# A change to a kernel

A Trainium2 kernel in raw Bass. Each change is traced through the code before it is run; then its result is given, and at the end why.

## The inputs

From the reference program:

~~~python
D_MODEL = 2048
BATCH = 1
SEQ = 256
DEPTH = 2
CHUNK = 64
Q_BLOCK = 128
N_A = DEPTH // 2
N_B = DEPTH - N_A
PLE_DIM = 256
RMS_EPS = 1e-6
NEG_INF = -1e30
SB_HEAD_DIM = 128
SB_HEADS = D_MODEL // SB_HEAD_DIM
SB_WIDTH = SB_HEADS * SB_HEAD_DIM
QK_NOPE_DIM = 128
QK_ROPE_DIM = 64
V_HEAD_DIM = 128
MLA_HEADS = D_MODEL // V_HEAD_DIM
Q_LORA_RANK = D_MODEL // 4
KV_LORA_RANK = D_MODEL // 4
MLA_WIDTH = MLA_HEADS * V_HEAD_DIM
QK_HEAD_DIM = QK_NOPE_DIM + QK_ROPE_DIM
ROPE_THETA = 10000.0
DEPTH_2 = 1
MIX_WIDTH = D_MODEL
ATTN_WIDTH = MIX_WIDTH // 2
CONV_WIDTH = MIX_WIDTH - ATTN_WIDTH
N_HEADS = 8
HEAD_DIM = ATTN_WIDTH // N_HEADS
QK_DIM = HEAD_DIM // 2
CONV_K = 3
D_FF = ((8 * D_MODEL + 3 * 256 - 1) // (3 * 256)) * 256
N_BUCKETS = 32
MAX_DISTANCE = 128
NORM_EPS = 1e-6
SUBLN_EPS = 1e-5
IN_COLS = 3 * ATTN_WIDTH + 3 * CONV_WIDTH
_drawn_inputs = setup_inputs
def setup_inputs(seed=0):
    out = dict(first_inputs(seed))
    for name, value in second_inputs(seed + 1).items():
        if name != "x":
            out[name + "_2"] = value
    return out
def setup_inputs(seed=0):
    import zlib
    import numpy as np
    out = dict(_drawn_inputs(seed))
    spreads = {}
    factors = {'lambda_q2_2': 8.0,
     'lambda_k2_2': 8.0,
     'subln_gain_2': 31.068,
     'conv_norm_gain_2': 22.538,
     'norm_ffn_post_2': 2.675,
     'lambda_q1_2': 64.0,
     'lambda_k1_2': 8.0}
    for name, (base, spread) in spreads.items():
        noise = np.random.default_rng([zlib.crc32(name.encode()), seed]).standard_normal(out[name].shape)
        drawn = base * np.exp(spread * noise) if base else spread * noise
        out[name] = __import__('jax').numpy.asarray(drawn.astype(out[name].dtype))
    for name, factor in factors.items():
        out[name] = (out[name] * factor).astype(out[name].dtype)
    return out
~~~

## The kernel

This version passes the check below. Parts that the changes do not touch are left out, as marked.

~~~python
import math
from contextlib import ExitStack
import numpy as np
import concourse.bass as bass
from concourse import mybir
F32 = mybir.dt.float32
F32R = mybir.dt.float32r
BF16 = mybir.dt.bfloat16
ALU = mybir.AluOpType
ACT = mybir.ActivationFunctionType
AX = mybir.AxisListType
P = 128
S = 256
D = 2048
KD = D // P
ROWS = [("pre0", 16), ("pre1", 16), ("mixpre", 16), ("post0", 16), ("post1", 16), ("kv", 16), ("mixpost", 16),
        ("ffnpre", 16), ("ffnpost", 16), ("ckv", 4), ("cq", 4), ("cw0", 8), ("cw1", 8), ("cw2", 8), ("cn", 8),
        ("sub", 1)]
DFF = 5632
NRAW = 3
NSPL = 4
AHEAD = 4
CH = 1024
CONST = ["ident", "flip", "tri", "ones", "perm", "mask", "cos", "sin", "negones"]
CW = {"cos": 256, "sin": 256}
class Queue:
    def __init__(self, sem):
        self.sem, self.n, self.ops, self.seen = sem, 0, [], {}
    def wait(self, *tokens):
        for t in tokens:
            if t is None:
                continue
            if isinstance(t, list):
                self.wait(*t)
                continue
            sem, value = t
            if self.seen.get(sem, 0) < value:
                self.seen[sem] = value
                self.ops.append(lambda e, sem=sem, value=value: e.wait_ge(sem, value))
    def do(self, fn, *tokens, inc=True):
        self.wait(*tokens)
        if not inc:
            self.ops.append(fn)
            return None
        self.n += 1
        self.ops.append(lambda e: fn(e).then_inc(self.sem, 1))
        return (self.sem, self.n)
    def dma(self, fn, sem, value, *tokens):
        self.wait(*tokens)
        self.ops.append(lambda e: fn(e).then_inc(sem, 16))
        return (sem, value)
    def play(self, eng):
        for op in self.ops:
            op(eng)
def build(nc, a, cst, onehot, gains, lams, out, stop=None):
    ctx = ExitStack()
    with ctx:
        BASE = 16512
        pos = [BASE]
        def at(name, shape, dt, off):
            return nc.alloc_sbuf_tensor_at(name, shape, dt, offset=off)
        def sb(name, shape, dt=F32):
            n = int(np.prod(shape[1:])) * (2 if dt == BF16 else 4)
            t = at(name, shape, dt, pos[0])
            pos[0] += (n + 31) // 32 * 32
            return t
        xT = sb("xT", [P, KD, S])
        H = sb("H", [P, KD, 2 * S], F32R)
        R1 = pos[0]
        O = at("O", [P, KD, 2 * S], F32R, R1)
        SL = [R1 + 32768 + 18432 * s for s in range(2)]
        qT = [at(f"qT{s}", [P, 4, S], F32, SL[s]) for s in range(2)]
# ... lines 73 to 76 left out
        T = at("T", [P, KD, S], F32, SL[0])
        PP = at("PP", [P, KD, S], F32, SL[1])
        RAWL = at("RAWL", [P, 4, S], F32, SL[1])
        GC = at("GC", [P, 4, S], F32, SL[0] + 12288)
        CT = [at(f"CT{m}", [P, 4, S], F32, SL[1 - m] + 12288 * (1 - m)) for m in range(2)]
        XNAT = at("XNAT", [P, 2, D], F32, BASE + 16384)
        TNAT = at("TNAT", [P, 2, D], F32, BASE + 32768)
        ACTS = at("ACTS", [P, 24, 2 * S], F32R, R1)
        T2 = at("T2", [P, KD, S], F32, R1 + 49152)
        SG = at("SG", [P, 4, S], F32, R1 + 65536)
        XN = at("XN", [P, 2, D], F32, SL[0])
        YN = at("YN", [P, 2, D], F32, R1)
        GN = at("GN", [P, 2, P], F32, SL[1])
        OH = at("OH", [32, 384], F32, SL[1] + 1024)
        RB = at("RB", [32, 8], F32, SL[1] + 2560)
        MR = at("MR", [1, 384], F32, SL[1] + 2592)
        BV = at("BV", [8, 384], F32, SL[1] + 4128)
        LM = at("LM", [1, 4, 64], F32, SL[1] + 5664)
        LP = at("LP", [1, 2, 64], F32, SL[1] + 6688)
        LS = at("LS", [1, 8], F32, SL[1] + 7200)
        NG = at("NG", [P, 2, P], F32, SL[1] + 7232)
        pos[0] = R1 + 69632
        L1 = pos[0]
        CKV = sb("CKV", [P, 4, 2 * S], F32R)
        CQ = sb("CQ", [P, 4, 2 * S], F32R)
        RT = at("RT", [P, 8, S], F32, L1)
        KR = sb("KR", [P, S])
        PN = sb("PN", [P, 2, S])
        RAW = sb("RAW", [P, NRAW, CH])
        WH = sb("WH", [P, NSPL, CH], F32R)
        WL = sb("WL", [P, NSPL, CH], F32R)
        NCST = sum(CW.get(n, P) for n in CONST)
        CS = sb("CS", [P, NCST])
        C, off = {}, 0
# ... lines 111 to 115 left out
        GAIN = sb("GAIN", [P, 256])
        NLAM = sb("NLAM", [P, 3])
        TMP = [sb(f"TMP{i}", [P, 2, S]) for i in range(2)]
        SQ = sb("SQ", [P, 2, S])
        ACC = sb("ACC", [P, 2, S])
        RSX = sb("RSX", [P, S])
        RS = sb("RS", [P, S])
        RC = sb("RC", [P, 2])
        F1 = sb("F1", [P, 2, 384])
        F2 = sb("F2", [P, 2, 384])
        RV, RW = SQ[:, 0, :], SQ[:, 1, :]
        SM = sb("SM", [P, 16])
        TMPG = [sb(f"TMPG{i}", [P, 2, S]) for i in range(2)]
        if pos[0] > 229344:
            raise ValueError(f"SBUF over by {pos[0] - 229344}")
        ps = ctx.enter_context(nc.psum_tensor("ps", [P, 8, 512], F32))
        bvd = nc.dram_tensor("bvd", (8, 384), F32, kind="Internal").ap()
        def sem(name):
            return ctx.enter_context(nc.semaphore(name))
        s_pe, s_act, s_dve = sem("s_pe"), sem("s_act"), sem("s_dve")
# ... lines 136 to 138 left out
        def program(chunks_known):
            PE, AC, DV, SP, GP = Queue(s_pe), Queue(s_act), Queue(s_dve), Queue(None), Queue(None)
            chunks = []
            def V(fn, *t):
                return DV.do(fn, *t)
            def A(fn, *t):
                return AC.do(fn, *t)
            table = [None]
            def act(o, i, f, *t, **kw):
                need = 1 if f in (ACT.Exp, ACT.Ln) else 2 if f in (ACT.Silu, ACT.Sigmoid) else table[0]
                if need == 1 and table[0] != 1:
                    AC.do(lambda e: e.preload_act_table_set("natural_log_exp_and_others"), inc=False)
                table[0] = need
                return A(lambda e: e.activation(o, i, f, **kw), *t)
            def tt(o, x, y, op, *t):
                return V(lambda e: e.tensor_tensor(o, x, y, op), *t)
            def ts(o, x, s1, s2, op0, op1, *t):
                if op1 is None:
                    return V(lambda e: e.tensor_scalar(o, x, s1, None, op0), *t)
                return V(lambda e: e.tensor_scalar(o, x, s1, s2, op0, op1), *t)
            def stt(o, x, s, y, op0, op1, *t):
                return V(lambda e: e.scalar_tensor_tensor(out=o, in0=x, scalar=s, in1=y, op0=op0, op1=op1), *t)
            def mm(o, l, r, start=False, *t, inc=False):
                return PE.do(lambda e: e.matmul(o, l, r, start=start, stop=True, skip_group_check=True), *t, inc=inc)
            def tr(o, i, *t, inc=False):
                idn = C["ident"] if i.shape[0] == P else C["ident"][0:i.shape[0], 0:i.shape[0]]
                return PE.do(lambda e: e.transpose(o, i, idn), *t, inc=inc)
            small = [0]
            def load(dst, src, q=None, *t):
                i = small[0]
                small[0] += 1
                return (q or GP).dma(lambda e: e.dma_start(dst, src), s_in[i], 16, *t)
# ... lines 171 to 188 left out
            def split_chunk():
                i = split[0]
                if i >= len(chunks_known):
                    return
                split[0] += 1
                r, w, n = i % NRAW, i % NSPL, chunks_known[i][1]
                raw, hi, lo = RAW[:, r, 0:n], WH[:, w, 0:n], WL[:, w, 0:n]
                th = act(hi, raw, ACT.Copy, raw_tok[i], spl_free.get(i - NSPL))
                spl_tok[i] = tt(lo, raw, hi.bitcast(F32), ALU.subtract, th)
                raw_free[i] = [th, spl_tok[i]]
                load_chunk()
            def next_chunk(parts, n):
                i = len(chunks)
                chunks.append((parts, n))
                if chunks_known:
                    while split[0] <= min(i + AHEAD - 1, len(chunks_known) - 1):
                        split_chunk()
                return i
            bg = []
            fg = []
            def step(q):
                while q:
                    try:
                        next(q[0])
                        return
                    except StopIteration:
                        q.pop(0)
            def bgstep():
                step(bg)
            def drain():
                while bg:
                    step(bg)
            def at_once(q, gen, n=0):
                for _ in range(n):
                    next(gen)
                q.append(gen)
            def need(d, n):
                while n not in d:
                    step(fg)
                    if n not in d:
                        step(bg)
                return d[n]
            bank_free = {b: None for b in range(8)}
            ring = [0]
            def take(n):
                b = ring[0]
                ring[0] = (b + n) % 6
                return b
            def dense(src, c0, nt, kts, xs, xt, per=2, natural=False, view=None):
                nk = len(kts)
                b0 = take(2 if natural else (nt + 1) // 2 * 2)
                w = nt * P
                toks = []
                for ci in range(0, nk, per):
                    ks = kts[ci:ci + per]
                    if view:
                        parts = [p for j, k in enumerate(ks) for p in view(j, k)]
                    else:
                        parts = [(0, len(ks) * w, src[ks[0] * P:(ks[-1] + 1) * P, c0:c0 + w]
                                  .rearrange("(c p) n -> p c n", p=P))]
                    i = next_chunk(parts, len(ks) * w)
                    if chunks_known:
                        PE.wait(spl_tok[i])
                    hi = WH[:, i % NSPL, 0:len(ks) * w].rearrange("p (c n) -> p c n", n=w)
                    lo = WL[:, i % NSPL, 0:len(ks) * w].rearrange("p (c n) -> p c n", n=w)
                    last_chunk = ci + per >= nk
                    if natural:
                        if ci == 0:
                            PE.wait(bank_free[b0], bank_free[b0 + 1])
                        for j, k in enumerate(ks):
                            n = ci + j
                            PE.wait(xt(n))
                            for t in range(2):
                                xh = xs[:, n, t * P:(t + 1) * P]
                                xl = xs[:, n, S + t * P:S + (t + 1) * P]
                                o = ps[:, b0 + t, :]
                                mm(o, xh, hi[:, j, :], n == 0)
                                mm(o, xh, lo[:, j, :])
                                end = mm(o, xl, hi[:, j, :], inc=(t == 1 and j == len(ks) - 1))
                        if last_chunk:
                            toks.append((b0, end))
                    else:
                        for t in range(nt):
                            b = (b0 + t) % 6
                            if ci == 0:
                                PE.wait(bank_free[b])
                            for j, k in enumerate(ks):
                                n = ci + j
                                PE.wait(xt(n))
                                wh, wl = hi[:, j, t * P:(t + 1) * P], lo[:, j, t * P:(t + 1) * P]
                                mm(ps[:, b, :], wh, xs[:, n, :], n == 0)
                                fin = j == len(ks) - 1 and (t == nt - 1 or (last_chunk and t % 2 == 1))
                                end = mm(ps[:, b, S:2 * S], wl, xs[:, n, 0:S], inc=fin)
                            if last_chunk and (t % 2 == 1 or t == nt - 1):
                                toks.append((b - t % 2, end))
                    spl_free[i] = end
                    step(fg)
                    step(bg)
                return toks
            def halves(b, n=2):
                return ps[:, b:b + n, 0:S], ps[:, b:b + n, S:2 * S]
            def release(b, tok, n=2):
                for i in range(n):
                    bank_free[b + i] = tok
            def sum_pair(o, b, tok, *t, n=2):
                x, y = halves(b, n)
                r = act(o, y, ACT.Copy, tok, *t)
                r = tt(o, x, o, ALU.add, r)
                release(b, r, n)
                return r
            tmp_free = [None, None]
            tmp_at = [0]
            def tmp():
                i = tmp_at[0]
                tmp_at[0] = 1 - i
                return i, TMP[i]
            def bc(ap, n=2):
                return ap.unsqueeze(1).broadcast_to([P, n, ap.shape[-1]])
            def split_x(src, dst, k0, n, dep, *war):
                th = act(dst[:, k0:k0 + n, 0:S], src, ACT.Copy, dep, *war)
                return tt(dst[:, k0:k0 + n, S:2 * S], src, dst[:, k0:k0 + n, 0:S].bitcast(F32),
                          ALU.subtract, th)
            st = {"first": True, "acc": None, "accfree": None}
            sq_free, sq_open = [None], []
            def sq_add(src, dep, defer=False):
                if st["first"]:
                    st["acc"] = act(ACC[:, :, :], src, ACT.Square, dep, st["accfree"])
                    st["first"] = False
                    return st["acc"]
                flush()
                t = act(SQ[:, :, :], src, ACT.Square, dep, sq_free[0])
                def add():
                    st["acc"] = sq_free[0] = tt(ACC[:, :, :], ACC[:, :, :], SQ[:, :, :], ALU.add, t, st["acc"])
                sq_open.append(add)
                if not defer:
                    flush()
                return t
            def flush():
                if sq_open:
                    sq_open.pop()()
            chains = [0]
            def later(n, gen):
                while chains[0]:
                    yield
                for _ in range(n):
                    yield
                yield from gen
            def rstd(dim, eps, rs, done, cols=False):
                flush()
                PE.wait(bank_free[6], st["acc"])
                mm(ps[:, 6, 0:S], C["ones"], ACC[:, 0, :], True)
                t = mm(ps[:, 6, 0:S], C["ones"], ACC[:, 1, :], inc=True)
                st["accfree"], st["first"] = t, True
                t = ts(RV, ps[:, 6, 0:S], 1.0 / dim, eps, ALU.mult, ALU.add, t)
                bank_free[6] = t
                sq_free[0] = t = rsqrt(rs[:, :], RV, RW, t)
                if cols:
                    yield
                    yield
                    PE.wait(bank_free[7], t)
                    tr(ps[:, 7, 0:P], rs[:, 0:P])
                    t2 = tr(ps[:, 7, P:S], rs[:, P:S], inc=True)
                    t2 = V(lambda e: e.tensor_copy(RC[:, :], ps[:, 7, 0:S:P]), t2)
                    bank_free[7] = t2
                    t = [t, t2]
                done[0] = t
            def rstd_now(dim, eps, rs=None):
                drain()
                d = {}
                for _ in rstd(dim, eps, rs or RS, d):
                    pass
                return d[0]
            def rsqrt(o, v, w, dep):
                t = act(w, v, ACT.Ln, dep)
                t = act(o, w, ACT.Exp, t, scale=-0.5)
                t = stt(w, o, -0.5, o, ALU.mult, ALU.mult, t)
                t = tt(w, w, v, ALU.mult, t)
                return stt(o, w, 1.5, o, ALU.add, ALU.mult, t)
            def norm_to(src, g0, dst, n, r, *war):
                toks = {}
                for c in range(0, n, 2):
                    i, tm = tmp()
                    for j in range(2):
                        t = stt(tm[:, j, :], src[:, c + j, :], GAIN[:, g0 + c + j:g0 + c + j + 1], RS[:, :],
                                ALU.mult, ALU.mult, r, tmp_free[i])
                    t = split_x(tm[:, :, :], dst, c, 2, t, *war)
                    tmp_free[i] = t
                    toks[c] = toks[c + 1] = t
                return toks
            def gained(c, g0, dst, toks, dep, *war, defer=False):
                gs = [GAIN[:, g0 + c + j:g0 + c + j + 1] for j in range(2)]
                for j in range(2):
                    th = act(dst[:, c + j, 0:S], xT[:, c + j, :], ACT.Copy, dep, *war, scale=gs[j])
                def low():
                    for j in range(2):
                        t = stt(dst[:, c + j, S:2 * S], xT[:, c + j, :], gs[j], dst[:, c + j, 0:S].bitcast(F32),
                                ALU.mult, ALU.subtract, th)
                    toks[c] = toks[c + 1] = t
                if defer:
                    return low
                low()
            t_ident = load(CS[:, 0:P], cst[:, 0:P], SP)
            xr = a["x"].rearrange("a (t p) d -> p (a t) d", p=P)
            t_x = []
            for m in range(4):
                t_x.append(load(XN[:, :, 512 * m:512 * m + 512], xr[:, :, 512 * m:512 * m + 512], SP))
                if chunks_known and m < NRAW:
                    load_chunk()
            gcol = {n: sum(r for _, r in ROWS[:i]) for i, (n, r) in enumerate(ROWS)}
            nrow2 = sum(r for _, r in ROWS) - P
            t_g0 = load(GN[:, 0, :], gains[0:P, :], AC)
            t_cst = load(CS[:, P:NCST], cst[:, P:NCST], AC)
            t_neg = load(NG[:, :, :], cst[:, NCST:NCST + 2 * P].rearrange("p (a b) -> p a b", a=2), AC)
            t_p = load(PN[:, :, :], a["p"][0, 0].rearrange("(t p) d -> p t d", p=P))
            t_g = load(GN[0:nrow2, 1, :], gains[P:P + nrow2, :])
            t_oh = load(OH[:, :], onehot[0:32, :])
            t_mr = load(MR[:, :], onehot[32:33, :])
            t_rb = load(RB[:, :], a["rel_bias_2"])
            t_lm = load(LM[:, :, :], lams)
            PE.wait(t_ident, t_g0)
            t = tr(ps[:, 7, 0:P], GN[:, 0, :], inc=True)
            t_g0 = V(lambda e: e.tensor_copy(GAIN[:, 0:P], ps[:, 7, 0:P]), t)
            bank_free[7] = t_g0
            t_h = {}
            def x_in():
                for c in range(0, KD, 2):
                    b = 4 + c // 2 % 2
                    PE.wait(bank_free[b])
                    for j in range(2):
                        for t in range(2):
                            e_ = tr(ps[:, b, j * S + t * P:j * S + (t + 1) * P],
                                    XN[:, t, (c + j) * P:(c + j + 1) * P], t_x[c // 4], inc=(j == 1 and t == 1))
                    t_v = V(lambda e, b=b, c=c: e.tensor_copy(
                        xT[:, c:c + 2, :], ps[:, b, :].rearrange("p (j s) -> p j s", j=2)), e_)
                    bank_free[b] = t_v
                    gained(c, gcol["pre0"], H, t_h, [t_v, t_g0])
                    yield
                for c in range(0, KD, 2):
                    sq_add(xT[:, c:c + 2, :], None)
                    if c % 4 == 2:
                        yield
                t_h["sq"] = True
            at_once(fg, x_in(), 2)
            r_a, late = {}, {}
            def p_split(t_p, *war):
                PE.wait(bank_free[7], t_p, *war)
                for k in range(2):
                    for t in range(2):
                        e_ = tr(ps[:, 7, k * S + t * P:k * S + (t + 1) * P], PN[:, t, k * P:(k + 1) * P],
                                inc=(k == 1 and t == 1))
                i, tm = tmp()
                t = V(lambda e: e.tensor_copy(tm[:, :, :], ps[:, 7, :].rearrange("p (k s) -> p k s", k=2)),
                      e_, tmp_free[i])
                bank_free[7] = t
                t = split_x(tm[:, :, :], CQ, 0, 2, t, *war)
                tmp_free[i] = t
                return [e_, t]
            def setup_late():
                yield from rstd_first()
                PE.wait(bank_free[7], t_g)
                t = tr(ps[:, 7, 0:nrow2], GN[0:nrow2, 1, :], inc=True)
                t = V(lambda e: e.tensor_copy(GAIN[:, P:P + nrow2], ps[:, 7, 0:nrow2]), t)
                bank_free[7] = t
                s0 = gcol["sub"]
                ts(GAIN[:, s0:s0 + 1], GAIN[:, s0:s0 + 1], 0.8, None, ALU.mult, None, t)
                yield
                V(lambda e: e.tensor_copy(identb[:, :], C["ident"]), t_cst)
                for j in range(2):
                    V(lambda e, j=j: e.tensor_copy(negb[j][:, :], NG[:, j, :]), t_neg)
                yield
                PE.wait(bank_free[6], t_oh, t_rb, t_mr)
                mm(ps[0:8, 6, 0:384], RB[:, :], OH[:, :], True)
                t = mm(ps[0:8, 6, 0:384], C["ones"][0:1, 0:8], MR[:, :], inc=True)
# ... lines 462 to 476 left out
                yield
                PE.wait(bank_free[7], t)
                t = mm(ps[:, 7, 0:3], C["ones"][0:1, :], LS[:, 4:7], True, inc=True)
                t = V(lambda e: e.tensor_copy(NLAM[:, :], ps[:, 7, 0:3]), t)
# ... lines 481 to 484 left out
            def rstd_first():
                while "sq" not in t_h:
                    yield
                yield
                PE.wait(t_cst)
                yield from rstd(D, 1e-6, RSX, r_a, True)
# ... lines 491 to 495 left out
            def pv(slot, vi, nb, w_tok, fin):
                for j in range(nb):
                    PE.wait(w_tok, fin)
                    vc = (vi + j) * P
                    mm(ps[:, 6 + j, 0:S], Vn[slot][:, 0, vc:vc + P], F1[:, j, 0:S], True)
                    t = mm(ps[:, 6 + j, P:S], Vn[slot][:, 1, vc:vc + P], F1[:, j, S:384], inc=(j == nb - 1))
                f_free["F1"] = t
                slot_pe[slot] = t
                return t
            def gate_out(slot, gi_, h0, t, g_tok):
                i, tm = tmp()
                t = tt(tm[:, :, :], ps[:, 6:8, 0:S], gT[slot][:, gi_:gi_ + 2, :], ALU.mult, t, g_tok, tmp_free[i])
                release(6, t)
                t = split_x(tm[:, :, :], OB[0], h0, 2, t, o_war[0])
                tmp_free[i] = t
                o_tok[h0] = o_tok[h0 + 1] = t
            def attn_a(slot, h0, i0, toks):
                PE.wait(bank_free[6], bank_free[7], toks[0:2])
                for j in range(2):
                    q, k = qT[slot][:, i0 + j, :], kT[slot][:, i0 + j, :]
# ... lines 516 to 545 left out
                gate_out(slot, i0, h0, t, toks)
            def softmax(b0, n, scale, t, lam=None):
                V(lambda e: e.tensor_reduce(SM[:, 0:n], ps[:, b0:b0 + n, 0:P], AX.X, ALU.max), t, f_free["SM"])
                t = V(lambda e: e.tensor_reduce(SM[:, 2:2 + n], ps[:, b0:b0 + n, P:384], AX.X, ALU.max))
# ... lines 550 to 560 left out
            def turn(j, t):
                PE.wait(t)
                tr(ps[:, 6 + j, 0:P], F2[:, j, 0:P])
                tr(ps[:, 6 + j, P:S], F2[:, j, P:S])
                return tr(ps[:, 6 + j, S:384], F2[:, j, S:384], inc=True)
            def attn_b(slot, h0, i0, toks, kr_tok):
                PE.wait(bank_free[6], bank_free[7], toks[0:4], kr_tok)
                for j in range(2):
                    b, i = 6 + j, i0 + j
# ... lines 570 to 598 left out
            def attn_c(slot, h, i, toks, rt_tok):
                PE.wait(bank_free[6], bank_free[7], toks, rt_tok)
                for j in range(2):
                    b, r0 = 6 + j, 64 * j
# ... lines 603 to 633 left out
                yield
                t = mm(ps[:, 7, 0:S], C["ones"], sq, True, t, inc=True)
                yield
                t = ts(vv, ps[:, 7, 0:S], 1.0 / P, NLAM[:, 2:3], ALU.mult, ALU.add, t)
                release(7, t, 1)
                t = ts(vv, vv, 2.0 ** -63, None, ALU.max, None, t)
                t = rsqrt(sq, vv, ww, t)
                s_ = gcol["sub"]
                t = stt(av, av, GAIN[:, s_:s_ + 1], sq, ALU.mult, ALU.mult, t)
                th = act(O[:, h, 0:S], av, ACT.Copy, t)
                t = tt(O[:, h, S:2 * S], av, O[:, h, 0:S].bitcast(F32), ALU.subtract, th)
                f_free["F1"] = f_free["F2"] = t
                o_tok[h] = t
            def proj(src, c0, xs, xt, dst, nk=KD, scale=1.0, natural=False, free=None, wk=2, view=None, nt=4,
                     r=None, silu=False):
                toks = dense(src, c0, nt, list(range(nk)), xs, xt, natural=natural, view=view, per=wk)
                if natural:
                    b, t = toks[0]
                    if r is None:
                        t = act(dst, ps[:, b:b + 2, :], ACT.Copy, t, free)
                    else:
                        for j in range(2):
                            t = act(dst[:, j, :], ps[:, b + j, :], ACT.Copy, t, need(r, 0), free,
                                    scale=RC[:, j:j + 1])
                    release(b, t)
                    return t
                return finish(toks, dst, scale, free, r, silu)
            def finish(toks, dst, scale=1.0, free=None, r=None, silu=False):
                ds = [dst[:, 2 * n_:2 * n_ + 2, :] for n_ in range(len(toks))]
                outs = [sum_pair(d, b, t, free) for d, (b, t) in zip(ds, toks)]
                if r is not None:
                    outs = [stt(d, d, scale, bc(RSX[:, :]), ALU.mult, ALU.mult, need(r, 0), t)
                            for d, t in zip(ds, outs)]
                if silu:
                    outs = [act(d, d, ACT.Silu, t) for d, t in zip(ds, outs)]
                return outs
            tmpg_free = [None, None]
            def chain(*stages):
                def gen():
                    for f in stages:
                        f()
                        yield
                    chains[0] -= 1
                chains[0] += 1
                fg.append(gen())
            def summed(toks, r=None):
                while chains[0]:
                    step(fg)
                outs = []
                for i, (b, t) in enumerate(toks):
                    tm = TMPG[i][:, :, :]
                    outs.append((i, tm, sum_pair(tm, b, t, tmpg_free[i])))
                if r is not None:
                    outs = [(i, tm, stt(tm, tm, 1.0, bc(RSX[:, :]), ALU.mult, ALU.mult, need(r, 0), t))
                            for i, tm, t in outs]
                return outs
            def out_proj(src, kts, xs, xt, dst, first=True, last=True, free=None, each=None):
                for m in range(4):
                    toks = dense(src, 512 * m, 4, kts, xs, xt)
                    if first:
                        outs = finish(toks, dst[:, 4 * m:4 * m + 4, :], free=free)
                    else:
                        outs = []
                        for n_, (i, tm, t) in enumerate(summed(toks)):
                            d = dst[:, 4 * m + 2 * n_:4 * m + 2 * n_ + 2, :]
                            tmpg_free[i] = t = tt(d, d, tm, ALU.add, t)
                            outs.append(t)
                    if last:
                        for n_, t in enumerate(outs):
                            sq_add(dst[:, 4 * m + 2 * n_:4 * m + 2 * n_ + 2, :], t)
                    if each:
                        each(m, outs)
            def residual(src, g0, r, toks, after):
                for c in range(0, KD, 2):
                    i, tm = tmp()
                    for j in range(2):
                        t = stt(tm[:, j, :], src[:, c + j, :], GAIN[:, g0 + c + j:g0 + c + j + 1], RS[:, :],
                                ALU.mult, ALU.mult, r, tmp_free[i])
                    t = tt(xT[:, c:c + 2, :], xT[:, c:c + 2, :], tm[:, :, :], ALU.add, t, st.get("xr"))
                    tmp_free[i] = t
                    rest_ = after(c, t)
                    if c:
                        rest()
                    rest = rest_
                    yield
                rest()
                yield
            def mixer_tail(l, w_out, wpp, wpg, then):
                out_proj(w_out, list(range(KD)), OB[0], lambda n: need(o_tok, n), T, free=[t_v_last[0]])
                pp_tok, x_tok = [], {}
                o_dead = (s_pe, PE.n)
                def pp(m):
                    toks = dense(wpp, 512 * m, 4, [0, 1], CQ, lambda n: need(late, "p")[1])
                    pp_tok.extend(finish(toks, PP[:, 4 * m:4 * m + 4, :], free=slot_pe[1]))
                def split_again(c, t):
                    th = act(O[:, c:c + 2, 0:S], xT[:, c:c + 2, :], ACT.Copy, t, o_dead)
                    def low():
                        x_tok[c] = x_tok[c + 1] = tt(O[:, c:c + 2, S:2 * S], xT[:, c:c + 2, :],
                                                     O[:, c:c + 2, 0:S].bitcast(F32), ALU.subtract, th)
                    return low
                pp(0)
                pp(1)
                r = rstd_now(D, 1e-6)
                at_once(fg, residual(T, gcol[f"post{l}"], r, None, split_again), 1)
                pp(2)
                pp(3)
                h_tok = {}
                for m in range(4):
                    toks = dense(wpg, 512 * m, 4, list(range(KD)), O, lambda n: need(x_tok, n))
                    outs = summed(toks)
                    outs = [(i, tm, act(tm, tm, ACT.Sigmoid, t)) for i, tm, t in outs]
                    cs = [4 * m, 4 * m + 2]
                    done = {}
                    def update(cs=cs, outs=outs, done=done):
                        ts_ = [tt(tm, tm, PP[:, c:c + 2, :], ALU.mult, t, pp_tok[c // 2])
                               for c, (i, tm, t) in zip(cs, outs)]
                        for c, t, (i, tm, _) in zip(cs, ts_, outs):
                            done[c] = tmpg_free[i] = tt(xT[:, c:c + 2, :], xT[:, c:c + 2, :], tm, ALU.add, t)
                    def next_h(n_, cs=cs, done=done):
                        c = cs[n_]
                        low = then(c, h_tok, done[c], o_dead)
                        sq_add(xT[:, c:c + 2, :], done[c], defer=True)
                        low()
                        flush()
                        st["xr"] = st["acc"]
                    chain(update, lambda f=next_h: f(0), lambda f=next_h: f(1))
                return h_tok, (s_pe, PE.n)
            t_v_last = [None]
            w = a["w_in_a"][0]
            th_ = lambda n: need(t_h, n)
            qs = 128 ** -0.5
            for j in range(4):
                s = j % 2
                if j >= 2:
                    need(o_tok, 4 * (j - 2) + 3)
                fr = [slot_pe[s]]
                if j == 1:
                    need(late, "t")
                    fr = [late["t"], late["bv"]]
                tq = proj(w, 512 * j, H, th_, qT[s], scale=qs, free=fr, r=r_a)
                tk = proj(w, D + 512 * j, H, th_, kT[s], free=fr, r=r_a)
                tv = proj(w, 2 * D + 512 * j, H, th_, Vn[s][:, :, :], natural=True, free=fr, r=r_a)
                tg = []
                for i0 in (0, 2):
                    bg.append(attn_a(s, 4 * j + i0, i0, [tq, tk, tv, tg]))
                tg += proj(w, 3 * D + 512 * j, H, th_, gT[s], free=fr, r=r_a, silu=True)
            h_free = (s_pe, PE.n)
            pn_free = need(late, "p")[0]
            t_kv, dead = mixer_tail(0, a["w_out_a"][0], a["w_ple_proj"][0], a["w_ple_gate"][0],
                                    lambda c, toks, t, w_: gained(c, gcol["kv"], H, toks, t, h_free, defer=True))
            if stop != "a":
                t_p1 = load(PN[:, :, :], a["p"][1, 0].rearrange("(t p) d -> p t d", p=P), SP, pn_free)
                r_b, t_hb, kr = {}, {}, {}
                bg.append(later(2, rstd(D, 1e-6, RSX, r_b, True)))
                def make_hb():
                    for c in range(0, KD, 2):
                        gained(c, gcol["pre1"], O, t_hb, None, dead)
                        yield
                fg.append(make_hb())
                wd = a["w_dkv"]
                def latent(src, c0, xs, xt, gname, dst, cqd):
                    outs = proj(src, c0, xs, xt, RAWL, r=r_b)
                    for n_, t in enumerate(outs):
                        sq_add(RAWL[:, 2 * n_:2 * n_ + 2, :], t)
                    def norm():
                        d = {}
                        yield from later(2, rstd(512, 1e-6, RS, d))
                        for k_, v in norm_to(RAWL, gcol[gname], dst, 4, d[0]).items():
                            cqd[k_] = v
                    return norm()
                def rope(xs, t, res):
                    yield
                    PE.wait(bank_free[7], t)
                    for n_, x in enumerate(xs):
                        e_ = mm(ps[:, 7, n_ * S:(n_ + 1) * S], C["perm"], x, n_ == 0, inc=True)
# ... lines 809 to 822 left out
                def view(j, k):
                    src = wd[k * P:(k + 1) * P, 512:576]
                    return [(j * P, 64, src), (j * P + 64, 64, src)]
# ... lines 826 to 835 left out
                for j in range(4):
# ... lines 837 to 846 left out
                    def group_g():
                        return proj(a["w_in_b"][0], 512 + 512 * j, O, lambda n: need(t_hb, n), gT[s],
                                    free=fr, r=r_b, silu=True)
# ... lines 850 to 856 left out
                    for i0 in (0, 2):
                        def both(i0=i0, s=s, j=j, toks=[tk, tq, tr_, tv, tg], qr=qr):
                            yield from attn_b(s, 4 * j + i0, i0, toks, [kr[0], qr[0]])
                        bg.append(both())
# ... lines 861 to 864 left out
                def p_again():
                    late["p"] = p_split(t_p1, cq_dead)
                    yield
# ... lines 868 to 870 left out
            if stop not in ("a", "b"):
# ... lines 872 to 890 left out
                for m in range(2):
# ... lines 892 to 898 left out
                    def fir(n_, m=m, t_u=t_u, t_y=t_y):
                        cws = [[GAIN[:, gcol[f"cw{q}"] + ch:gcol[f"cw{q}"] + ch + 1] for q in range(3)]
                               for ch in (4 * m + 2 * n_, 4 * m + 2 * n_ + 1)]
                        uy = [(GC[:, 2 * n_ + jj, :], CT[m][:, 2 * n_ + jj, :]) for jj in range(2)]
                        tk_ = [ts(y, u, cw[2], None, ALU.mult, None, t_u[n_], slot_pe[0] if m else None)
                               for (u, y), cw in zip(uy, cws)]
                        tk_ = [stt(y[:, 1:S], u[:, 0:S - 1], cw[1], y[:, 1:S], ALU.mult, ALU.add, t)
                               for t, (u, y), cw in zip(tk_, uy, cws)]
                        tk_ = [stt(y[:, 2:S], u[:, 0:S - 2], cw[0], y[:, 2:S], ALU.mult, ALU.add, t)
                               for t, (u, y), cw in zip(tk_, uy, cws)]
                        t_y.append(tk_[1])
                    if m == 1:
                        need(o_tok, 3)
                    chain(lambda f=fir: f(0), lambda f=fir: f(1))
                    toks = dense(w, 3072 + 512 * m, 4, list(range(KD)), H, th2)
                    outs = summed(toks, r_c)
                    def conv(n_, m=m, outs=outs, t_y=t_y):
                        i, tm, t = outs[n_]
                        c2 = CT[m][:, 2 * n_:2 * n_ + 2, :]
                        tmpg_free[i] = t = tt(c2, c2, tm, ALU.mult, t, t_y[n_])
                        sq_add(c2, t)
                    chain(lambda f=conv: f(0), lambda f=conv: f(1))
                h2_dead = (s_pe, PE.n)
                def conv_norm():
                    d = {}
                    yield from later(2, rstd(1024, 1e-6, RS, d))
                    cn = gcol["cn"]
                    for c in range(0, 8, 2):
                        i, tm = tmp()
                        for j in range(2):
                            t = stt(tm[:, j, :], CT[c // 4][:, c % 4 + j, :], GAIN[:, cn + c + j:cn + c + j + 1], RS[:, :],
                                    ALU.mult, ALU.mult, d[0], tmp_free[i])
                        t = split_x(tm[:, :, :], O, 8 + c, 2, t)
                        tmp_free[i] = t
                        o_tok[8 + c] = o_tok[9 + c] = t
                        yield
                bg.append(conv_norm())
                out_proj(a["w_out_2"][0], list(range(KD)), O, lambda n: need(o_tok, n), T)
                r = rstd_now(D, 1e-6)
                t_h3, r_d = {}, {}
                def h3(c, t):
                    low = gained(c, gcol["ffnpre"], H, t_h3, t, h2_dead, defer=True)
                    sq_add(xT[:, c:c + 2, :], t, defer=True)
                    def rest():
                        low()
                        if c == KD - 2:
                            flush()
                            st["xr"] = st["acc"]
                            bg.append(later(1, rstd(D, 1e-6, RSX, r_d)))
                    return rest
                at_once(fg, residual(T, gcol["mixpost"], r, None, h3), 1)
            if stop not in ("a", "b", "c"):
                th3 = lambda n: need(t_h3, n)
                wg, wu, wdn = a["w_gate_2"][0], a["w_up_2"][0], a["w_down_2"][0]
                acts_free = (s_pe, PE.n)
                for part, (f0, f1) in enumerate(((0, 6), (6, 11))):
                    a_tok = {}
                    for f in range(f0, f1):
                        toks = dense(wg, 512 * f, 4, list(range(KD)), H, th3)
                        need(t_h3, KD - 1)
                        sg = finish(toks, SG, r=r_d, silu=True)
                        toks = dense(wu, 512 * f, 4, list(range(KD)), H, th3)
                        outs = summed(toks, r_d)
                        def up(n_, outs=outs, sg=sg, f=f, f0=f0, war=acts_free, a_tok=a_tok):
                            i, tm, t = outs[n_]
                            t = tt(tm, tm, SG[:, 2 * n_:2 * n_ + 2, :], ALU.mult, t, sg[n_])
                            k = 4 * (f - f0) + 2 * n_
                            tmpg_free[i] = a_tok[k] = a_tok[k + 1] = split_x(tm, ACTS, k, 2, t, war)
                        chain(lambda f=up: f(0), lambda f=up: f(1))
                    acts = lambda n, a_tok=a_tok: need(a_tok, n)
                    if part == 0:
                        out_proj(wdn, list(range(4 * f0, 4 * f1)), ACTS, acts, T2, last=False)
                        acts_free = (s_pe, PE.n)
                h3_dead = (s_pe, PE.n)
                x_done = st["xr"]
                def to_rows(src, m, dst, dep):
                    PE.wait(bank_free[6], bank_free[7], dep)
                    for t in range(2):
                        for j in range(4):
                            e_ = tr(ps[:, 6 + t, j * P:(j + 1) * P], src[:, 4 * m + j, t * P:(t + 1) * P],
                                    inc=(t == 1 and j == 3))
                    yield
                    t_ = act(dst[:, :, 512 * m:512 * m + 512], ps[:, 6:8, :], ACT.Copy, e_, h3_dead)
                    release(6, t_)
                    rows_tok[0] = t_
# ... lines 984 to 1028 left out
            for m in range(4):
                next(fin)
                next(fin)
                for t in range(2):
                    b = take(2)
                    PE.wait(bank_free[b], x_done[4 * m + 2])
                    for j in range(4):
                        e_ = tr(ps[:, b, j * P:(j + 1) * P], xT[:, 4 * m + j, t * P:(t + 1) * P], inc=(j == 3))
# ... lines 1037 to 1045 left out
        _, PE, AC, DV, SP, GP = program(chunks)
        block = ctx.enter_context(nc.Block())
        @block.tensor
        def _(e):
            PE.play(e)
        @block.vector
        def _(e):
            DV.play(e)
        @block.scalar
        def _(e):
            AC.play(e)
        @block.gpsimd
        def _(e):
            GP.play(e)
        @block.sync
        def _(e):
            SP.play(e)
_INS = ["x", "p", "w_in_a", "w_out_a", "w_in_b", "w_uq", "w_out_b", "w_dkv", "w_uk", "w_uv", "w_ple_proj",
# ... lines 1064 to 1094 left out
def kernel(**inputs):
# ... lines 1096 to 1099 left out
    for name in _INS:
        v = np.ascontiguousarray(inputs[name])
        arrays[f"in_{name}"] = v
        aps[name] = nc.dram_tensor(f"in_{name}", v.shape, mybir.dt.from_np(v.dtype), kind="ExternalInput").ap()
    cst, oh = constants()
    arrays["cst"], arrays["oh"] = cst, oh
    c_ap = nc.dram_tensor("cst", cst.shape, F32, kind="ExternalInput").ap()
    o_ap = nc.dram_tensor("oh", oh.shape, F32, kind="ExternalInput").ap()
# ... lines 1108 to 1113 left out
    g_ap = nc.dram_tensor("gains", arrays["gains"].shape, F32, kind="ExternalInput").ap()
    l_ap = nc.dram_tensor("lams", arrays["lams"].shape, F32, kind="ExternalInput").ap()
    y = nc.dram_tensor("out", (1, S, D), F32, kind="ExternalOutput").ap()
# ... lines 1117 to 1119 left out
STOP = None
~~~

## The check

Each version is built for the chip and then run in the instruction-level simulator with its race detector on. The run must end, and the outputs must be finite and agree with the reference within bounds. A version can fail by a data race, a semaphore race, a deadlock, NaN or inf, wrong values, a read of memory that it has not written, or a refusal by the build. The simulator fills memory that was never written with NaN and refuses most reads of bytes that still belong to an earlier tile. The race detector takes semaphore waits and drains, with what follows from them, as order. Queue order serves between TensorE's matmuls and transposes, except in the row-tile case below; on another engine it does not order a compute instruction's write after an earlier compute instruction's read, whatever the distance. It also counts as data races, when nothing orders them, two engines on one PSUM bank and 32-partition quadrant, reads included; two matmuls from different row tiles of one tiling mode into one bank and quadrant; and two Pool instructions in which different Q7 cores both read or both write the same 16 partitions, the cores being counted from each operand's start partition. A wait on an engine's compute instruction covers its earlier compute instructions. Most reads of SBUF or PSUM bytes last written under another tensor's name are refused, padding included.

## Change 1, to the kernel above

~~~diff
--- before.py
+++ after.py
@@ -310,6 +310,13 @@
                           ALU.subtract, th)
             st = {"first": True, "acc": None, "accfree": None}
             sq_free, sq_open = [None], []
+            def sq_pe(src, dep, first):
+                t = act(SQ[:, :, :], src, ACT.Square, dep, sq_free[0])
+                def add():
+                    PE.wait(t, bank_free[6] if first else None)
+                    mm(ps[:, 6, 0:S], C["ones"], SQ[:, 0, :], first)
+                    st["bank"] = sq_free[0] = mm(ps[:, 6, 0:S], C["ones"], SQ[:, 1, :], inc=True)
+                return add
             def sq_add(src, dep, defer=False):
                 if st["first"]:
                     st["acc"] = act(ACC[:, :, :], src, ACT.Square, dep, st["accfree"])
@@ -334,11 +341,13 @@
                     yield
                 yield from gen
             def rstd(dim, eps, rs, done, cols=False):
-                flush()
-                PE.wait(bank_free[6], st["acc"])
-                mm(ps[:, 6, 0:S], C["ones"], ACC[:, 0, :], True)
-                t = mm(ps[:, 6, 0:S], C["ones"], ACC[:, 1, :], inc=True)
-                st["accfree"], st["first"] = t, True
+                t = st.pop("bank", None)
+                if t is None:
+                    flush()
+                    PE.wait(bank_free[6], st["acc"])
+                    mm(ps[:, 6, 0:S], C["ones"], ACC[:, 0, :], True)
+                    t = mm(ps[:, 6, 0:S], C["ones"], ACC[:, 1, :], inc=True)
+                    st["accfree"], st["first"] = t, True
                 t = ts(RV, ps[:, 6, 0:S], 1.0 / dim, eps, ALU.mult, ALU.add, t)
                 bank_free[6] = t
                 sq_free[0] = t = rsqrt(rs[:, :], RV, RW, t)
@@ -410,23 +419,29 @@
             t_g0 = V(lambda e: e.tensor_copy(GAIN[:, 0:P], ps[:, 7, 0:P]), t)
             bank_free[7] = t_g0
             t_h = {}
+            def fetch(c):
+                b = 4 + c // 2 % 2
+                PE.wait(bank_free[b])
+                for j in range(2):
+                    for t in range(2):
+                        e_ = tr(ps[:, b, j * S + t * P:j * S + (t + 1) * P],
+                                XN[:, t, (c + j) * P:(c + j + 1) * P], t_x[c // 4], inc=(j == 1 and t == 1))
+                t_v = V(lambda e: e.tensor_copy(
+                    xT[:, c:c + 2, :], ps[:, b, :].rearrange("p (j s) -> p j s", j=2)), e_)
+                bank_free[b] = t_v
+                return t_v
             def x_in():
+                t_n = fetch(0)
                 for c in range(0, KD, 2):
-                    b = 4 + c // 2 % 2
-                    PE.wait(bank_free[b])
-                    for j in range(2):
-                        for t in range(2):
-                            e_ = tr(ps[:, b, j * S + t * P:j * S + (t + 1) * P],
-                                    XN[:, t, (c + j) * P:(c + j + 1) * P], t_x[c // 4], inc=(j == 1 and t == 1))
-                    t_v = V(lambda e, b=b, c=c: e.tensor_copy(
-                        xT[:, c:c + 2, :], ps[:, b, :].rearrange("p (j s) -> p j s", j=2)), e_)
-                    bank_free[b] = t_v
+                    t_v = t_n
+                    if c + 2 < KD:
+                        t_n = fetch(c + 2)
                     gained(c, gcol["pre0"], H, t_h, [t_v, t_g0])
                     yield
                 for c in range(0, KD, 2):
-                    sq_add(xT[:, c:c + 2, :], None)
-                    if c % 4 == 2:
-                        yield
+                    sq_add(xT[:, c:c + 2, :], t_n, defer=True)
+                    yield
+                flush()
                 t_h["sq"] = True
             at_once(fg, x_in(), 2)
             r_a, late = {}, {}
@@ -658,12 +673,15 @@
                     release(b, t)
                     return t
                 return finish(toks, dst, scale, free, r, silu)
+            def scaled(toks, dst, scale, r):
+                ds = [dst[:, 2 * n_:2 * n_ + 2, :] for n_ in range(len(toks))]
+                return [stt(d, d, scale, bc(RSX[:, :]), ALU.mult, ALU.mult, need(r, 0), t)
+                        for d, t in zip(ds, toks)]
             def finish(toks, dst, scale=1.0, free=None, r=None, silu=False):
                 ds = [dst[:, 2 * n_:2 * n_ + 2, :] for n_ in range(len(toks))]
                 outs = [sum_pair(d, b, t, free) for d, (b, t) in zip(ds, toks)]
                 if r is not None:
-                    outs = [stt(d, d, scale, bc(RSX[:, :]), ALU.mult, ALU.mult, need(r, 0), t)
-                            for d, t in zip(ds, outs)]
+                    outs = scaled(outs, dst, scale, r)
                 if silu:
                     outs = [act(d, d, ACT.Silu, t) for d, t in zip(ds, outs)]
                 return outs
@@ -687,7 +705,7 @@
                     outs = [(i, tm, stt(tm, tm, 1.0, bc(RSX[:, :]), ALU.mult, ALU.mult, need(r, 0), t))
                             for i, tm, t in outs]
                 return outs
-            def out_proj(src, kts, xs, xt, dst, first=True, last=True, free=None, each=None):
+            def out_proj(src, kts, xs, xt, dst, first=True, last=True, free=None, each=None, gain=None):
                 for m in range(4):
                     toks = dense(src, 512 * m, 4, kts, xs, xt)
                     if first:
@@ -701,14 +719,19 @@
                     if last:
                         for n_, t in enumerate(outs):
                             sq_add(dst[:, 4 * m + 2 * n_:4 * m + 2 * n_ + 2, :], t)
+                            if gain is not None:
+                                flush()
+                                for j in range(2):
+                                    c = 4 * m + 2 * n_ + j
+                                    t_out[c] = act(dst[:, c, :], dst[:, c, :], ACT.Copy, st["acc"],
+                                                   scale=GAIN[:, gain + c:gain + c + 1])
                     if each:
                         each(m, outs)
-            def residual(src, g0, r, toks, after):
+            t_out = {}
+            def residual(src, r, after):
                 for c in range(0, KD, 2):
                     i, tm = tmp()
-                    for j in range(2):
-                        t = stt(tm[:, j, :], src[:, c + j, :], GAIN[:, g0 + c + j:g0 + c + j + 1], RS[:, :],
-                                ALU.mult, ALU.mult, r, tmp_free[i])
+                    t = tt(tm[:, :, :], src[:, c:c + 2, :], bc(RS[:, :]), ALU.mult, r, tmp_free[i], t_out[c + 1])
                     t = tt(xT[:, c:c + 2, :], xT[:, c:c + 2, :], tm[:, :, :], ALU.add, t, st.get("xr"))
                     tmp_free[i] = t
                     rest_ = after(c, t)
@@ -719,7 +742,8 @@
                 rest()
                 yield
             def mixer_tail(l, w_out, wpp, wpg, then):
-                out_proj(w_out, list(range(KD)), OB[0], lambda n: need(o_tok, n), T, free=[t_v_last[0]])
+                out_proj(w_out, list(range(KD)), OB[0], lambda n: need(o_tok, n), T, free=[t_v_last[0]],
+                         gain=gcol[f"post{l}"])
                 pp_tok, x_tok = [], {}
                 o_dead = (s_pe, PE.n)
                 def pp(m):
@@ -732,9 +756,9 @@
                                                      O[:, c:c + 2, 0:S].bitcast(F32), ALU.subtract, th)
                     return low
                 pp(0)
+                r = rstd_now(D, 1e-6)
                 pp(1)
-                r = rstd_now(D, 1e-6)
-                at_once(fg, residual(T, gcol[f"post{l}"], r, None, split_again), 1)
+                at_once(fg, residual(T, r, split_again), 1)
                 pp(2)
                 pp(3)
                 h_tok = {}
@@ -770,8 +794,10 @@
                 if j == 1:
                     need(late, "t")
                     fr = [late["t"], late["bv"]]
-                tq = proj(w, 512 * j, H, th_, qT[s], scale=qs, free=fr, r=r_a)
+                tq = proj(w, 512 * j, H, th_, qT[s], scale=qs, free=fr, r=r_a if j else None)
                 tk = proj(w, D + 512 * j, H, th_, kT[s], free=fr, r=r_a)
+                if j == 0:
+                    tq = scaled(tq, qT[0], qs, r_a)
                 tv = proj(w, 2 * D + 512 * j, H, th_, Vn[s][:, :, :], natural=True, free=fr, r=r_a)
                 tg = []
                 for i0 in (0, 2):
@@ -933,20 +959,20 @@
                         o_tok[8 + c] = o_tok[9 + c] = t
                         yield
                 bg.append(conv_norm())
-                out_proj(a["w_out_2"][0], list(range(KD)), O, lambda n: need(o_tok, n), T)
+                out_proj(a["w_out_2"][0], list(range(KD)), O, lambda n: need(o_tok, n), T, gain=gcol["mixpost"])
                 r = rstd_now(D, 1e-6)
                 t_h3, r_d = {}, {}
                 def h3(c, t):
                     low = gained(c, gcol["ffnpre"], H, t_h3, t, h2_dead, defer=True)
-                    sq_add(xT[:, c:c + 2, :], t, defer=True)
+                    add = sq_pe(xT[:, c:c + 2, :], t, c == 0)
                     def rest():
                         low()
+                        add()
                         if c == KD - 2:
-                            flush()
-                            st["xr"] = st["acc"]
+                            st["xr"] = st["bank"]
                             bg.append(later(1, rstd(D, 1e-6, RSX, r_d)))
                     return rest
-                at_once(fg, residual(T, gcol["mixpost"], r, None, h3), 1)
+                at_once(fg, residual(T, r, h3), 1)
             if stop not in ("a", "b", "c"):
                 th3 = lambda n: need(t_h3, n)
                 wg, wu, wdn = a["w_gate_2"][0], a["w_up_2"][0], a["w_down_2"][0]
~~~

### Trace

1. The hunks, in order.
 - `sq_pe` is new: ScalarE squares into `SQ`, and PE matmuls with `C["ones"]` into bank 6, columns 0:S. It sets `st["bank"]` and `sq_free[0]`.
 - `rstd` pops `"bank"` and, if present, skips the `ACC` matmuls.
 - `x_in` gets `fetch`, one pair ahead, through banks 4 and 5. Squares are deferred, with one yield per pair.
 - `scaled` is split out of `finish`.
 - `out_proj` gets `gain`: an in-place ScalarE copy with scale on `dst`, with tokens in `t_out`.
 - `residual` uses one `tt` with `bc(RS)`.
 - `mixer_tail` passes `gain` and moves `rstd_now` between `pp(0)` and `pp(1)`.
 - For j = 0, `tq` is scaled after `tk`.
 - `h3` uses `sq_pe` instead of `sq_add`.

2. `fetch`. Trip c=0 calls `fetch(0)` (bank 4) and `fetch(2)` (bank 5), then `gained(0)` on `[t_v, t_g0]`. Trip c=2 fetches pair 4 into bank 4, after `PE.wait(bank_free[4])`, which is the DVE copy of pair 0. Trip c=14 fetches nothing. The lambda reads `b` and `c` as locals of that `fetch` call, so late binding does no harm. Can the ring of `dense` collide with banks 4 and 5? The first `dense` takes 0 to 3. It needs `t_h[15]` before its end, so every fetch is recorded before the second `take` reaches bank 4, and that one waits on `bank_free[4]`.

3. Squares in `x_in`. `sq_add(..., t_n, defer=True)`: `t_n` is the last DVE copy, and a wait on it covers the earlier ones. Each call runs `flush()` before its new Square, so `sq_free[0]` is current when `SQ` is rewritten. The trailing `flush()` comes before `t_h["sq"]`, which `rstd_first` awaits. This path holds.

4. Delayed scaling of `tq`. With `r=None`, `finish` returns the DVE tokens of `sum_pair`. `scaled(tq, qT[0], qs, r_a)` then does `stt` in place, waiting on each of them and on `need(r, 0)`. `tq` is rebound before `attn_a` receives it. `qT[0]` overlays `XN`; the first writer in `sum_pair` waits on a PE token later than all transposes of `XN`. No unordered access here.

5. `gain` in `out_proj`. Does the in-place copy overwrite `dst` while a Square still reads it? After `sq_add`, `flush()` runs. `st["acc"]` is then the Square's own token (first pair) or the DVE add that waited on the Square (later pairs). The copy waits on it, so write after read is closed. `GAIN` columns: post0 starts at 48, post1 at 64, mixpost at 96, all ending at or below 112, hence filled by `t_g0`, on which ScalarE already waited in `gained`. The immediate `t_out[c]` index covers both columns of a pair, and `residual` waits on `t_out[c + 1]`, the later of the two on the same engine. The math is T·gain·RS as before, with the sum of squares taken ahead of the gain.

6. `residual`: `tt(tm, src, bc(RS), mult)` has two SBUF inputs, both starting at partition 0. This is legal. Token `r` covers `RS`.

7. The move of `rstd_now`: all `sq_add` of `T` are recorded by then, and it drains `bg` itself. `pp(1)` touches `CQ`, `PP` and ring banks only, so `RS` and bank 6 are undisturbed. This closes.

8. `h3` and `sq_pe`. Bank 6 stays open as an accumulation through the `residual` generator. Does another user enter bank 6? `rstd_now` drained `bg`, the ring covers 0 to 5, and the next `rstd` is queued only in the last `rest`. `first` is true for c=0 alone, and that add waits on `bank_free[6]`. So the bank is sound, and `st.pop("bank")` is met by that `rstd`.

9. Is `SQ` protected between pairs? It is one buffer. In `residual` the order is `rest_ = after(c, t)`, then `if c: rest()`, so the deferred part of pair c−2 is recorded after the Square of pair c.
 - Trip c=0: `after(0)` records ScalarE Square(0) into `SQ`, waiting on `t` and `sq_free[0]` (the `rsqrt` token of `rstd_now`). `add` of pair 0 is only returned.
 - Trip c=2: `after(2)` records Square(2) into `SQ`. `sq_free[0]` is still the same `rsqrt` token, since `add` of pair 0 has not run. Only then does `rest()` of pair 0 run `low()` and `add()`, which record `PE.wait(t0, bank_free[6])` and the two matmuls reading `SQ[:, 0, :]` and `SQ[:, 1, :]`.

10. Does some other wait order Square(2) against the matmuls of pair 0? Square(2) waits on the DVE add of `xT` for c=2. That add depends on `tmp_free`, `t_out`, `st["xr"]` and `r`, none of them a later PE token. Square(2) cannot wait on those matmuls, because they had no token yet. In the other direction, the matmuls wait on Square(0) only. `low()` of pair 0 is a DVE op and orders nothing for `SQ`. So a ScalarE write and a TensorE read of `SQ` are unordered.

11. The old path: `sq_add` called `flush()` ahead of its Square. That recorded the previous add and updated `sq_free[0]`, so the buffer was ordered even with `defer=True`. `sq_pe` has no such line. At c=4, `sq_free[0]` holds the matmul token of pair 0, not pair 2, so Square(4) is likewise unordered with the matmuls of pair 2. The same lag runs to c=14, where Square(14) knows the matmul of pair 10 and not of pair 12. Besides the race, a matmul may sum a later pair's squares, giving a wrong `RSX` for the feed-forward.

12. Could a deadlock come first? PE waits on Square(c−2), and Square(c) waits at most on the matmuls of pair c−4, so there is no cycle. The build meets legal operands: fp32 matmuls on `C["ones"]` and `SQ`, like those on `ACC` in `rstd`.

13. Partly left-out bodies (attn_a, attn_b, attn_c, load_chunk, rope, rows, setup_late, softmax) do not bear on this. The printed lines settle it: the forecast is a data race on `SQ`, met first in the `residual` of the mixpost stage between Square(2) on ScalarE and the pair-0 matmuls on TensorE. Wrong values are possible too but rank behind it, as they depend on timing.

Verdict before the run: it fails with a data race (chance of passing: 3 in 100).

### Result

The version failed with a data race.

~~~text
RaceCondition: Single-core race (core 0)
WRITE(SQ_100) without proper synchronization with prior op READ(SQ_100) which is PE instruction #7791, but this WRITE is only synchronized with PE instructions through #7790.
Prior Instruction I-8392 :  PE Matmult wait:S[s_dve]>=1274 out=[dt.float32@ps_set+3072:[[4096, 128], [1, 256]]] in=[dt.float32@SQ_100_set:[[512, 128], [1, 256]], dt.float32@CS_92_set+384:[[1408, 128], [1, 128]]] start_tensor_calc=True stop_tensor_calc=True tile_size=(128, 128) tile_position=(0, 0) 
Current Instruction I-18637 : ACT Activation out=[dt.float32@SQ_100_set:[[512, 128], [1, 512]]] in=[dt.float32@xT_49_set+512:[[4096, 128], [1, 512]], 0, 1, 0] func=ActivationFunctionType.Square  update:S[s_act]++1
~~~

## Trying a fix

Steps 9 to 11 found it: I-18637 is Square(2), reading `xT`+512 and writing `SQ`; I-8392, PE #7791, is pair 0's first matmul. The repair must record each `add` before the next Square, so `sq_free[0]` holds its matmul token; `sq_open` and `flush()` already do this.

~~~diff
--- before.py
+++ after.py
@@ -312,4 +312,5 @@
             sq_free, sq_open = [None], []
             def sq_pe(src, dep, first):
+                flush()
                 t = act(SQ[:, :, :], src, ACT.Square, dep, sq_free[0])
                 def add():
@@ -317,5 +318,5 @@
                     mm(ps[:, 6, 0:S], C["ones"], SQ[:, 0, :], first)
                     st["bank"] = sq_free[0] = mm(ps[:, 6, 0:S], C["ones"], SQ[:, 1, :], inc=True)
-                return add
+                sq_open.append(add)
             def sq_add(src, dep, defer=False):
                 if st["first"]:
@@ -965,9 +966,9 @@
                 def h3(c, t):
                     low = gained(c, gcol["ffnpre"], H, t_h3, t, h2_dead, defer=True)
-                    add = sq_pe(xT[:, c:c + 2, :], t, c == 0)
+                    sq_pe(xT[:, c:c + 2, :], t, c == 0)
                     def rest():
                         low()
-                        add()
                         if c == KD - 2:
+                            flush()
                             st["xr"] = st["bank"]
                             bg.append(later(1, rstd(D, 1e-6, RSX, r_d)))
~~~

Each Square now waits on the second matmul of the pair before, which covers both reads of `SQ`. The last `rest` flushes pair 14 before `st["bank"]` is read, so all eight pairs reach bank 6. The new wait names an instruction recorded earlier, so no cycle arises, and no space is added. The remaining risk is a fault later in the feed-forward stage that this race hid, which looks small. Chance of passing: 89 in 100.

The patched version passed the check.

The pass confirms that flushing each `add` before the next Square closes the race, with all eight pairs summed in bank 6; the patched version was not run on a chip. It cures the fault and gives up overlap of a Square with the previous pair's matmuls. "Each Square now waits" is too wide: Square(0) waits on the `rsqrt` token. "must" holds for one buffer. Calling `rest()` before `after(c, t)` in `residual` is another place.

## Why change 1 failed

When one engine overwrites a buffer that another engine reads, semaphore waits must order the write after the read, directly or through what other waits imply. The rule is in the message and in the Trainium skill's overview, which says engines synchronize only through semaphores and calls unsynced access a real hazard. Before the change, `sq_add` ran `flush()` before each Square into `SQ`, renewing `sq_free[0]` where an add was open. A chip could sum pair 2's squares for pair 0's: harm, not run.

The trace in hindsight. The forecast was right, by the right cause. Step 9 decided it, with step 10 ruling out other waits. Step 11's lag recounts correctly: Square(14) knows pair 10.

Step 3 is false in "Each call runs `flush()` before its new Square": the first call takes the `st["first"]` branch into `ACC` and returns without it. Step 11's "`sq_add` called `flush()` ahead of its Square" is too wide in the same way, though it holds for every Square into `SQ`.

Step 2 is false in "Trip c=0 calls `fetch(0)`": that call stands before the loop, and trip c=0 calls `fetch(2)` alone. The banks and the order are as it says.

Step 10 is false in "the matmuls wait on Square(0) only": pair 0's also wait on `bank_free[6]`, as step 9 says.

Step 7 is too narrow in "`pp(1)` touches `CQ`, `PP` and ring banks only": its `dense` also reads `WH` and `WL`, and steps `fg` and `bg`. The fault does not lie there.

The first result settles step 12's doubt: build and run got as far as the race, with no deadlock before it. Wrong values, in step 11, stay unseen in the failing version; the patched version agreed with the reference.

To carry over. When a buffer's free token is set inside a deferred closure, run two trips of the caller and check whether the next write is recorded before that closure; if it is, one buffer is not enough unless the closure is recorded first or another wait orders the write after its read.
